# A change to a kernel

A Trainium2 kernel in raw Bass. Each change is traced through the code before it is run; then its result is given, and at the end why.

## The inputs

From the reference program:

~~~python
D_MODEL = 1024
BATCH = 1
SEQ = 256
DEPTH = 2
MEM_LEN = 256
MLA_HEADS = 8
MLA_NOPE = 64
MLA_ROPE = 32
MLA_V = 64
Q_LORA = 384
KV_LORA = 256
ROPE_THETA = 10000.0
Q_BLOCK = 128
HG_HEADS = 4
HG_KDIM = 128
HG_VDIM = 128
HG_CHUNK = 64
MEM_HEADS = 4
MEM_HDIM = 128
D_FF = 2816
N_BRANCH = 3
NORM_EPS = 1e-6
MLA_QK = MLA_NOPE + MLA_ROPE
HG_K = HG_HEADS * HG_KDIM
HG_V = HG_HEADS * HG_VDIM
MEM_W = MEM_HEADS * MEM_HDIM
IN_SPLITS = (Q_LORA, KV_LORA, MLA_ROPE, HG_K, HG_K, HG_V, HG_V, MEM_W, N_BRANCH * D_MODEL)
D_IN = sum(IN_SPLITS)
PLE_DIM = 256
NEG_INF = -1e30
NUM_BUCKETS = 32
MAX_DISTANCE = 128
A_HEADS = 4
A_HEAD_DIM = 64
A_QBLOCK = 128
B_HEADS = 8
B_GROUPS = 2
B_REP = B_HEADS // B_GROUPS
B_HEAD_DIM = 64
B_CMP_LEN = 32
B_CMP_STRIDE = 16
B_CMP_HIDDEN = 256
B_SEL_BLOCK = 64
B_SEL_TOPK = 16
B_WINDOW = 512
B_QBLOCK = 64
B_SEL_FORCE = 1e6
C_HEADS = 8
C_GROUPS = 2
C_REP = C_HEADS // C_GROUPS
C_HEAD_DIM = 64
C_WINDOW = 128
C_QBLOCK = 128
def setup_inputs(seed=0):
    out = dict(first_inputs(seed))
    for name, value in second_inputs(seed + 1).items():
        if name != "x":
            out[name + "_2"] = value
    return out
def setup_inputs(seed=0):
    import zlib
    import numpy as np
    out = dict(_drawn_inputs(seed))
    spreads = {}
    factors = {'ffn1_norm': 4.054,
     'mix_norm': 3.247,
     'q_lat_norm': 8.0,
     'kv_lat_norm': 8.0,
     'hg_out_norm': 6.089,
     'mem_norm': 8.0,
     'ffn2_norm': 4.488,
     'diff_subln_2': 2.749,
     'nsa_cmp_pos_2': 2.927,
     'swa_sinks_2': 8.0}
    for name, (base, spread) in spreads.items():
        noise = np.random.default_rng([zlib.crc32(name.encode()), seed]).standard_normal(out[name].shape)
        drawn = base * np.exp(spread * noise) if base else spread * noise
        out[name] = jnp.asarray(drawn.astype(out[name].dtype))
    for name, factor in factors.items():
        out[name] = (out[name] * factor).astype(out[name].dtype)
    return out
~~~

## The kernel

This version passes the check below. Parts that the changes do not touch are left out, as marked.

~~~python
import numpy as np
import concourse.bass as bass
from concourse import mybir
from concourse.alu_op_type import AluOpType as ALU
from contextlib import ExitStack
REGION_WORDS = 26420
TAIL = 24880
FP = mybir.dt.float32
FR = mybir.dt.float32r
I32 = mybir.dt.int32
ACT = mybir.ActivationFunctionType
AX = mybir.AxisListType
P = 128
T = 256
NT = T // P
D = 1024
DK = D // P
FF = 2816
FK = FF // P
DEPTH = 2
EPS = 1e-6
NEG = -1e30
MLA_H, NOPE, ROPE = 8, 64, 32
QK = NOPE + ROPE
Q_LORA, KV_LORA = 384, 256
HG_H, CHUNK = 4, 64
MEM_H = 4
LEVELS = 8
A_H = 4
N_CMP, CMP_STRIDE, CMP_LEN = 15, 16, 32
BUCKETS, BIAS_H = 32, 20
LAM_INIT = [0.8 - 0.6 * float(np.exp(-0.3 * l)) for l in range(DEPTH)]
TURN = (6.28125, 0.001934051513671875, 2.0 * float(np.pi) - 6.28125 - 0.001934051513671875)
BANKS = 8
BIAS_WRITES, BIAS_READS = 8, 4
# ... lines 36 to 42 stand in the diff
C_Q, C_KV, C_KR, C_HQ, C_HF, C_HI, C_HG, C_MQ, C_GATE = 0, 384, 640, 672, 1184, 1696, 2208, 2720, 3232
(D_AQ, D_AK, D_AV, D_BQ, D_BKC, D_BVC, D_BKS, D_BVS, D_BKW, D_BVW, D_BG, D_CQ, D_CK, D_CV,
 D_GATE) = (0, 512, 1024, 1536, 2048, 2176, 2304, 2432, 2560, 2688, 2816, 2840, 3352, 3480, 3608)
def blocks(qt):
    return min(N_CMP, ((qt + 1) * P - CMP_LEN) // CMP_STRIDE + 1)
class Tally:
    def __init__(self):
        self.n = {}
    def add(self, name, k=1):
        before = self.n.get(name, 0)
        self.n[name] = before + k
        return before
def constants():
    parts, at, n = [], {}, 0
    def put(name, a):
        nonlocal n
        full = np.zeros((P, a.shape[1]), np.float32)
        full[:a.shape[0]] = a
        parts.append(full)
        at[name] = n
        n += a.shape[1]
    put("ident", np.eye(P, dtype=np.float32))
    put("ones", np.ones((P, P), np.float32))
    s, t = np.arange(P)[:, None], np.arange(P)[None, :]
    put("pair0", (s == t).astype(np.float32))
    for l in range(LEVELS - 1):
        put(f"pair{l + 1}", ((s >> (l + 1) == t >> (l + 1)) & (s >> l & 1 == 0) & (t >> l & 1 == 1)).astype(np.float32))
    j = np.arange(2 * P)[None, :]
    put("causal", np.where(s - j + P >= 0, 0.0, NEG).astype(np.float32))
    swap = np.zeros((P, ROPE), np.float32)
    for i in range(ROPE // 2):
        swap[64 + ROPE // 2 + i, i] = -1.0
        swap[64 + i, ROPE // 2 + i] = 1.0
    put("swap", swap)
    freq = np.zeros((P, 1), np.float32)
    inv = (np.float32(10000.0) ** (-np.arange(0, ROPE, 2, dtype=np.float32) / np.float32(ROPE))).astype(np.float32)
    freq[64:96, 0] = np.concatenate([inv, inv])
    put("freq", freq)
    i = np.arange(2 * T)
    d = 255 - i
    m = np.maximum(d, 0)
    half = BUCKETS // 2
    large = half + (np.log(np.maximum(m, 1).astype(np.float32) / np.float32(half)) / np.float32(np.log(P / half))
                    * np.float32(BUCKETS - half)).astype(np.int32)
    bucket = np.where(m < half, m, np.minimum(large, BUCKETS - 1))
    hot = np.zeros((BUCKETS + 2, 2 * T), np.float32)
    hot[bucket, i] = 1.0
    hot[BUCKETS] = np.where(d < 0, NEG, 0.0)
    hot[BUCKETS + 1] = np.where((d >= P), NEG, 0.0)
    put("hot", hot)
    rows = np.zeros((2, BIAS_H), np.float32)
    rows[0] = 1.0
    rows[1, 12:] = 1.0
    mask_rows = np.zeros((P, BIAS_H), np.float32)
    mask_rows[BUCKETS:BUCKETS + 2] = rows
    put("mask_rows", mask_rows)
    put("eps", np.full((P, 1), EPS, np.float32))
    put("sees", (np.arange(P) >= CMP_LEN - 1).astype(np.float32)[:, None])
    return np.concatenate(parts, axis=1), at
def constant_places():
    return constants()[1]
VECS = {}
def pack_vectors(v):
    parts, n = [], 0
    def put(name, a):
        nonlocal n
        a = np.asarray(a, np.float32)
        full = np.zeros((P, a.shape[1]), np.float32)
        full[:a.shape[0]] = a
        parts.append(full)
        VECS[name] = n
        n += a.shape[1]
    def cols(a):
        return np.asarray(a).reshape(-1, P).T
    for l in range(DEPTH):
        for name in ("ffn1_norm", "mix_norm", "q_lat_norm", "kv_lat_norm", "hg_out_norm", "mem_norm", "ffn2_norm"):
            put(f"{name}{l}", cols(v[name][l]))
        for k in range(4):
            put(f"norm_g{l}{k}", cols(v["norm_g_2"][l, k]))
        put(f"subln{l}", cols(v["diff_subln_2"][l]))
# ... lines 123 to 131 left out
class Plan:
    def __init__(self):
# ... lines 134 to 138 left out
        self.place = []
        self.before = []
        self.after = []
# ... lines 142 to 147 left out
        self.words = []
# ... lines 149 to 162 left out
    def slab(self, last, dmas=1, split=False, words=SLOT, places=BASE, pooled=False):
        s = len(self.slab_last)
        place = min(places, key=self.free_at)
        before = self.latest[place]
        self.latest[place] = s
        self.place.append(place)
        self.before.append(before)
        self.after.append(self.idle_from[place])
# ... lines 171 to 173 left out
        self.words.append(words)
# ... lines 175 to 180 left out
    def slabs(self, name, per_slab, dmas=1, split=False, words=SLOT, places=BASE):
# ... lines 182 to 184 left out
        for n in per_slab:
            self.total += n
            self.slab(self.total - 1 if n else self.total, dmas, split, words, places)
# ... lines 188 to 239 left out
def make_plan():
    pl = Plan()
    def ffn(name, places, mixed=False):
# ... lines 243 to 245 left out
        for q in range(DK // 2):
            for t, kt in enumerate(PARTS):
# ... lines 248 to 250 left out
                pl.slabs(name + ".out", [2 if t == len(PARTS) - 1 else 0], split=True, words=kt * 256, places=over)
# ... lines 252 to 259 left out
    for l in range(DEPTH):
# ... lines 261 to 263 left out
        for i, (c, width, n) in enumerate(WIN1):
            pl.slabs(L + f"win{i}", [n], split=c != C_KR, words=DK * width, places=MIX if i > 2 else BASE)
# ... lines 266 to 269 left out
            if i >= PAIRS_AFTER:
                pl.products(L + f"pairs{i - PAIRS_AFTER}", 2)
        if l == 0:
            pl.products("bias", 1)
        pl.slabs(L + "uq", [4, 4], places=MIX)
        pl.products(L + f"pairs{LEVELS}", 1)
        pl.slabs(L + "uk", [8], places=MIX)
        pl.slabs(L + "uv", [2], places=MIX)
        pl.products(L + "swap", 5)
        pl.products(L + "hg.o", 2)
        pl.slabs(L + "hg.gate0", [2] * 2, split=True)
        pl.products(L + "hg.norm", 2)
        pl.slabs(L + "hg.gate1", [2] * 2, split=True)
        pl.slabs(L + "hg.out", [4, 4])
        attention(L + "mla", "mla")
        pl.products(L + "mem.norm", 1)
        pl.idle(3)
        pl.slabs(L + "mla.out", [4, 4], split=True, places=SIDE)
        pl.slabs(L + "mem.kv", [2] * 4, split=True, places=SIDE)
        pl.idle(5)
        attention(L + "mem", "mem", ENDS)
        pl.idle(4)
        pl.slabs(L + "mem.out", [4, 4], split=True, places=ENDS)
        pl.slabs(L + "wout", [2] * 2, places=FEED_1)
        pl.slabs(L + "wout", [2] * 2, split=True, places=FEED_1)
        ffn(L + "ffn2", FEED_1)
    for l in range(DEPTH):
        L = f"2.{l}."
        ffn(L + "ffn1", FEED_2, mixed=True)
        pl.idle(6, 7)
        for i, (kind, _, width, n) in enumerate(WIN2):
            places = MIX if i > 2 else BASE
            pl.slabs(L + f"win{i}", [n], dmas={"pairs": 4, "keys": 2, "values": 2}.get(kind, 1),
                     split=kind not in ("gate", "kv"), words=DK * width, places=places)
            if kind == "shift":
                pl.twice.append(len(pl.slab_last) - 1)
            if i == 0:
                pl.products(L + "mix.norm", 1)
            if i in CMP_AFTER:
                pl.slabs(L + f"cmp{CMP_AFTER[i]}", [1], places=MIX)
            if i in TURN_AFTER:
                pl.products(L + f"turn{TURN_AFTER.index(i)}", 1)
            if i == CMP2_AFTER:
                pl.slabs(L + "cmp.out", [2], dmas=2, places=MIX)
        attention(L + "A", "A")
        pl.products(L + "C.early0", 1)
        pl.products(L + "A.norm", 2)
        pl.slab_first[L + "C.early"] = len(pl.slab_last)
        pl.products(L + "C.early1", EARLY - 1)
        for m in range(0, EARLY - 1, 2):
            pl.slab(pl.first[L + "C.early1"] + m, split=True, pooled=True)
        pl.slabs(L + "A.out", [4, 4], split=True)
        attention(L + "B", "B")
        pl.idle(3)
        pl.slabs(L + "B.out", [4, 4], dmas=2, places=SIDE)
        attention(L + "C", "C", SIDE)
        pl.idle(4)
        pl.slabs(L + "C.out", [4, 4], dmas=2, places=SIDE)
        pl.slabs(L + "wout", [2] * 2, places=FEED_2)
        pl.slabs(L + "wout", [2] * 2, split=True, places=FEED_2)
        ffn(L + "ffn2", FEED_2)
        pl.slabs(L + "ple.p", [8], places=FEED_2)
        pl.products(L + "ple.norm", 1)
        pl.slabs(L + "ple.gate", [2] * 4, split=True, places=FEED_2)
    pl.products("2.final.norm", 1)
    return pl
def build(nc, w, vec_places, out, scratch_rows):
    pl = make_plan()
    first, slab_first = pl.first, pl.slab_first
    cst = constant_places()
    n_cst, n_vec = w["cst"].shape[1], w["vec"].shape[1]
    block1 = [f"1.{l}." for l in range(DEPTH)]
    block2 = [f"2.{l}." for l in range(DEPTH)]
    ctx = ExitStack()
    with ctx:
        def sb(name, shape, dt=FP):
            return ctx.enter_context(nc.sbuf_tensor(name, shape, dt))
        def sem(name):
            return ctx.enter_context(nc.semaphore(name))
        cst_sb = sb("cst_sb", [P, n_cst])
# ... lines 350 to 356 stand in the diff
            raw.append(sb(f"RAW{i}", [P, SLOT]))
            low.append(nc.alloc_sbuf_tensor_at(f"WL{i}", [P, SLOT], FR, offset=at))
            high.append(sb(f"WH{i}", [P, SLOT], FR))
        V = sb("V", [P, T])
        RSTD = sb("RSTD", [P, T])
        COS = sb("COS", [P, T])
        SIN = sb("SIN", [P, T])
        SILU = sb("SILU", [P, 2, T])
        TMP = sb("TMP", [P, 2, 512])
        LB = sb("LB", [P, 6, HG_H])
        LAM = sb("LAM", [P, 6, DEPTH])
        TAB = sb("TAB", [P, BIAS_H])
        RCOL = sb("RCOL", [P, NT])
# ... lines 370 to 375 stand in the diff
        def region(*shape):
            n = int(np.prod(shape))
            a = REGION[:, used[0]:used[0] + n]
            used[0] += n
            assert used[0] <= REGION_WORDS, used[0]
            if len(shape) == 2:
                return a.rearrange("p (a b) -> p a b", b=shape[1])
            if len(shape) == 3:
                return a.rearrange("p (a b c) -> p a b c", b=shape[1], c=shape[2])
            if len(shape) == 4:
                return a.rearrange("p (a b c d) -> p a b c d", b=shape[1], c=shape[2], d=shape[3])
            return a
        def overlay(name, shape, at, dt=FR):
            return nc.alloc_sbuf_tensor_at(name, shape, dt, offset=region_base + 4 * at)
        for i, at in OVERLAYS.items():
            raw.append(overlay(f"RAW{i}", [P, SLOT], at, FP))
            low.append(overlay(f"WL{i}", [P, SLOT], at))
            high.append(overlay(f"WH{i}", [P, SLOT], at + SLOT))
        HH, HL = overlay("HH", [P, FK, T], 0), overlay("HL", [P, FK, T], FK * T)
        OTH, OTL = overlay("OTH", [P, 4, T], 2 * DK * T), overlay("OTL", [P, 4, T], TAIL)
        MH, ML = overlay("MH", [P, DK, T], 5120), overlay("ML", [P, DK, T], 8192)
        NAH, NAL = overlay("NAH", [P, 4, T], 12336), overlay("NAL", [P, 4, T], 13360)
        MEMH, MEML = overlay("MEMH", [P, DK, T], TAIL - 2 * DK * T), overlay("MEML", [P, DK, T], TAIL - DK * T)
        HF = U[:, 0:2, :]
        ACC, SQX = U[:, DK - 1, :], U[:, DK - 2, :]
        ACC_2, SQX_2 = U[:, DK - 3, :], U[:, DK - 4, :]
        used[0] = 0
        GATE = region(DK, T)
        MRG = region(DK, T)
        OT = region(4, T)
        PT = region(3, 2, 512)
        S = region(3, 2, 2, 260)
        both = used[0]
        used[0] = both - 3 * 2 * 2 * 260 - 2 * 2 * 512
        MK, MV = region(4, T), region(NT, 512)
        used[0] = both - 2 * 2 * 2 * 260
        Z, HK = region(HG_H * T), region(HG_H * T)
        used[0] = both
        CQ, CKV = region(3, T), region(2, T)
        QH, KH = region(MLA_H, T), region(MLA_H, T)
        latent_at = used[0]
        VM = region(NT, 512)
        MQ = region(4, T)
        LAT = TMP[:, 1, T:2 * T]
        LATENT_SQ = REGION[:, latent_at:latent_at + 5 * T].rearrange("p (k t) -> p k t", t=T)
        memory_at = used[0]
        HQ, HGT, VH = region(HG_H, T), region(HG_H, T), region(NT, 512)
        MEM_SQ = REGION[:, memory_at:memory_at + DK * T].rearrange("p (k t) -> p k t", t=T)
        GS = region(HG_H * T)
        HG_SQ = GS.rearrange("p (k t) -> p k t", t=T)
        HX = region(2, HG_H * T)
        MEM = HX.rearrange("p a (b t) -> p (a b) t", t=T)
        assert used[0] == TAIL
        AT = region(HG_H, 3, P)
        RESET = REGION[:, used[0] - HG_H * 3 * P:used[0] - HG_H * 3 * P + HG_H * T]
        KR = SILU
        used[0] = both
        AQ, AK, AV = region(4, T), region(4, T), region(NT, 512)
        BQ, CQ2 = region(4, T), region(4, T)
        KC2, VC2 = region(2, T), region(2, T)
        BKS, BKW, CK2 = region(T), region(T), region(T)
        BV, CV2 = region(NT, 2 * P), region(NT, P)
        BVS, BVW = BV[:, :, 0:P], BV[:, :, P:2 * P]
        BG = region(NT, 24)
        BLK = region(16, 30)
        GY, HID, HID2 = region(2, 30), region(2, 30), region(2, 30)
        BLK2 = region(16, 30)
        KCMP, VCMP = region(16), region(2, 64)
        WIN = region(BIAS_H, T)
        CS = region(3, 2, 16)
        PLE = MRG
        PIN = region(2, T)
        ps = ctx.enter_context(nc.psum_tensor("ps", [P, BANKS, 512], FP))
        ROWS = sb("ROWS", [P, 512])
        product_done = sem("product_done")
        evicted = [sem(f"evicted{b}") for b in range(BANKS)]
        weights_in = [sem(f"weights_in{i}") for i in range(PLACES)]
        inputs_in = sem("inputs_in")
        constants_read = sem("constants_read")
        gains_in = sem("gains_in")
        x_in = [sem(f"x_in{i}") for i in range(2)]
        x_squared = sem("x_squared")
        mem_in = sem("mem_in")
        mem_step = sem("mem_step")
        mem_high = sem("mem_high")
        mem_low = sem("mem_low")
        layer_in = sem("layer_in")
        windows_in = sem("windows_in")
        scratch_out = sem("scratch_out")
        result_out = sem("result_out")
        setup_done = sem("setup_done")
        angle_ready = sem("angle_ready")
        rope_ready = sem("rope_ready")
        squares_ready = sem("squares_ready")
        sum_ready = sem("sum_ready")
        weights_high = sem("weights_high")
        weights_low = sem("weights_low")
        weights_low_pool = sem("weights_low_pool")
        early_opened = sem("early_opened")
        u_full = sem("u_full")
        u_high = sem("u_high")
        u_low = sem("u_low")
        hidden_high = sem("hidden_high")
        hidden_low = sem("hidden_low")
        hidden_full = sem("hidden_full")
        gate_done = sem("gate_done")
        ple_added = sem("ple_added")
        ple_opened = sem("ple_opened")
        part_read = sem("part_read")
        mean_ready = sem("mean_ready")
        rstd_ready = sem("rstd_ready")
        normed = sem("normed")
        hidden_ready = sem("hidden_ready")
        max_ready = sem("max_ready")
        exp_done = sem("exp_done")
        probs_ready = sem("probs_ready")
        merged_ready = sem("merged_ready")
        merged_high = sem("merged_high")
        merged_low = sem("merged_low")
        roped = sem("roped")
        hg_vec = sem("hg_vec")
        hg_act = sem("hg_act")
        pair_ready = sem("pair_ready")
        keys_ready = sem("keys_ready")
        hg_opened = sem("hg_opened")
        hg_scaled = sem("hg_scaled")
        pairs_summed = sem("pairs_summed")
        result_ready = sem("result_ready")
        blocks_ready = sem("blocks_ready")
        opened = sem("opened")
        gelu_vec = sem("gelu_vec")
        gelu_act = sem("gelu_act")
        vec_step = sem("vec_step")
        act_step = sem("act_step")
        block = ctx.enter_context(nc.Block())
        def sums(kind, i, b, keys):
            if kind == "B":
                return CS[:, i % 3, :, keys] if b == 0 else S[:, i % 3, b - 1, :, keys]
            return S[:, i % 3, 0, :, keys]
        def early_gate(m):
            return SILU[:, m, :] if m < 2 else PIN[:, m - 2, :]
        def hidden_rows(kv):
# ... lines 518 to 532 left out
        def wait_weights(eng, s):
            eng.wait_ge(weights_in[pl.place[s]], pl.slab_in[s])
        def slot(s, kt, width):
            return raw[pl.place[s]][:, 0:kt * width].rearrange("p (k n) -> p k n", n=width)
        def once(s, order, **n):
            return raw[pl.place[s]][:, SLOT // 2:SLOT].rearrange(order, **n)
# ... lines 539 to 542 left out
        def raw_ap(s):
            if s in pl.twice:
                return once(s, "p (b d) -> p b d", d=64).unsqueeze(2).broadcast_to([P, SLOT // P, 2, 64])
            return raw[pl.place[s]][:, 0:pl.words[s]]
# ... lines 547 to 551 left out
        def part_high(s):
            return high[pl.place[s]][:, 0:pl.words[s]]
        def part_low(s):
            return low[pl.place[s]][:, 0:pl.words[s]]
# ... lines 556 to 567 left out
        def _(sp):
# ... lines 569 to 585 left out
            def load(s, *pairs):
                room(s)
                for dst, src in pairs:
                    sp.dma_start(dst, src).then_inc(weights_in[pl.place[s]], 16)
# ... lines 590 to 733 left out
        def _(pe):
# ... lines 735 to 949 left out
            for l, L in enumerate(block1):
# ... lines 951 to 1053 left out
                halves(L + "mla.out", 4, (OTH, OTL), attention_numbers(first[L + "mla"], "mla")[3])
# ... lines 1055 to 1072 left out
                halves(L + "mem.out", 4, (OTH, OTL), attention_numbers(first[L + "mem"], "mem")[3])
                project_out(L + "wout")
                ffn(L + "ffn2")
            for l, L in enumerate(block2):
# ... lines 1077 to 1150 left out
                halves(L + "A.out", 4, (NAH, NAL), [])
# ... lines 1152 to 1154 left out
                def b_scores(i):
                    q = [BQ[64 * g:64 * g + 64, i // 2, i % 2 * P:(i % 2 + 1) * P] for g in range(2)]
# ... lines 1157 to 1170 left out
                attention(L + "C", "C",
                          lambda i: [[(CQ2[64 * g:64 * g + 64, i // 2, i % 2 * P:(i % 2 + 1) * P], CK2[64 * g:64 * g + 64, 0:(i % 2 + 1) * P])
# ... lines 1173 to 1517 left out
        def _(dve):
# ... lines 1519 to 1671 left out
            def attention(name, kind, scale, window=None, lam=None, sinks=None):
# ... lines 1673 to 1731 left out
                def outputs(i):
# ... lines 1733 to 1738 left out
                    if kind in ("mla", "mem"):
                        part = slice(2 * j, 2 * j + 2) if kind == "mem" else j
                        link(v_.tensor_copy(OTH[:, part, q], src))
                        v_.tensor_tensor(OTL[:, part, q], src, OTH[:, part, q].bitcast(FP), ALU.subtract).then_inc(evicted[o[i] % BANKS], 1)
# ... lines 1743 to 2044 left out
            for l, L in enumerate(block2):
# ... lines 2046 to 2083 left out
                for i, (kind, c, width, count) in enumerate(WIN2):
# ... lines 2085 to 2089 left out
                    if kind in ("tiles", "pairs"):
                        for c0, dst in ((D_CQ, CQ2), (D_BQ, BQ), (D_AK, AK), (D_AQ, AQ)):
# ... lines 2092 to 2134 left out
                link(v_.tensor_copy(NAH[:], OT))
                v_.tensor_tensor(NAL[:], OT, NAH[:].bitcast(FP), ALU.subtract).then_inc(normed, 1)
# ... lines 2137 to 2197 left out
~~~

## The check

Each version is built for the chip and then run in the instruction-level simulator with its race detector on. The run must end, and the outputs must be finite and agree with the reference within bounds. A version can fail by a data race, a semaphore race, a deadlock, NaN or inf, wrong values, a read of memory that it has not written, or a refusal by the build. The simulator fills memory that was never written with NaN and refuses most reads of bytes that still belong to an earlier tile.

## Change 1, to the kernel above

~~~diff
--- before.py
+++ after.py
@@ -36,7 +36,8 @@
 SLOT = 2048
 GAINS = 8
 BASE = (0, 1, 2)
-OVERLAYS = {3: 11312, 4: 15408, 5: 19504, 6: 0, 7: 4096}
+OVERLAYS = {3: 11344, 4: 15440, 5: 19536, 6: 16, 7: 4112}
+ROUND, MOVING, STILL = 512, 448, 0
 FEED_1, FEED_2, MIX, SIDE, ENDS = BASE + (3, 4, 5), BASE + (3, 4), BASE + (6, 7), BASE + (3,), BASE + (3, 5)
 PLACES = len(BASE) + len(OVERLAYS)
 PARTS = (8, 8, 6)
@@ -350,7 +351,13 @@
         vec_sb = sb("vec_sb", [P, n_vec])
         X = sb("X", [P, DK, T])
         U = sb("U", [P, DK, T])
+        def gap(name, place):
+            words = (place - (nc.sbuf_base + 31) // 32 * 32) % ROUND // 4
+            if words:
+                sb(name, [P, words])
+        gap("GAP_U", MOVING)
         UH, UL = sb("UH", [P, DK, T], FR), sb("UL", [P, DK, T], FR)
+        gap("GAP_W", STILL)
         raw, low, high = [], [], []
         for i in BASE:
             at = (nc.sbuf_base + 31) // 32 * 32
@@ -370,6 +377,7 @@
         JOINED = sb("JOINED", [P, 2, DK])
         MX = sb("MX", [P, 3, 3, 2])
         SUM = sb("SUM", [P, 3, 3, 2])
+        gap("GAP_R", MOVING)
         region_base = (nc.sbuf_base + 31) // 32 * 32
         REGION = sb("REGION", [P, REGION_WORDS])
         used = [0]
~~~

### Trace

1. Hunks in order.
 - Hunk 1 moves the overlays. Places 3, 4 and 5 rise 32 words and places 6 and 7 rise 16. It also adds `ROUND, MOVING, STILL`.
 - Hunk 2 adds `gap`, which pads before `UH`/`UL` to byte 448 modulo 512, and before the base slots to byte 0.
 - Hunk 3 pads before `REGION`. No semaphore, bank or loop changes.

2. Do the pads fit and hold? Each is below 512 bytes.
 - Constants are 2103 words, 8412 bytes. X, U, UH and UL are 32768. Three base raw/high pairs are 49152, since low is allocated at `offset=at`.
 - V, RSTD, COS and SIN are 4096; SILU 2048; TMP 4096; the small tensors about 440; REGION 105680; ROWS 2048. The sum is about 208740, plus padding and `vec_sb`.
 - The Trainium skill gives about 208 KiB usable, 212992 bytes. That leaves about 4250 bytes. The printed vector entries come to roughly 600 bytes and some entries are left out. Three pads add at most 1488. They probably fit, though the exact total cannot be formed. `region_base` is computed after the pad, so views and overlays move together. Nobody reads the pads.

3. New overlay extents, in words; each place takes 4096 (raw/low, then high).
 - Place 3: 11344–15440, high at 13392–15440.
 - Place 4: 15440–19536.
 - Place 5: 19536–23632.
 - Place 6: 16–4112.
 - Place 7: 4112–8208.
 None overlap one another, and all end below 26420. What lies in the newly covered edges?

4. Common part: GATE 0–2048, MRG to 4096, OT to 5120, PT to 8192, S to 11312, so `both` is 11312. Place 6 now reaches 16 words of OT, and place 7 reaches 16 words of S. MIX slabs precede the attention that writes S: `uv` ahead of `mla`, `cmp.out` ahead of `A`. An S write follows a score product that comes later than those slabs' products in the PE's order. The Trainium skill states that matmuls complete in program order. Z begins at 9232, clear of 8208. OT was already under place 7. No printed line shows a conflict here.

5. Block 1: CQ 11312, CKV 12080, QH 12592, KH 14640–16688. Place 3's new top, 15408–15440, is the start of KH head 3. `pl.idle(3)` follows `attention(L + "mla", "mla")`, when all of KH is spent. Place 4's new top is in HQ. Place 5's new top lies in HX, also covered by MEML at 22832–24880; `pl.idle(5)` follows `mem.kv`, the reader of MEML. HH and HL end at 11264, below 11344. Block 1 closes.

6. Block 2 starts again at 11312: AQ to 12336, AK to 13360, AV to 14384, BQ to 15408, CQ2 15408–16432. The old place 3 ended at 15408, exactly where CQ2 begins. The new one covers 15408–15440, which is `CQ2[:, 0, 0:32]`.

7. Is CQ2 alive while place 3 is in use? The plan reads `attention(L + "B", "B")`, `pl.idle(3)`, B.out with `places=SIDE`, `attention(L + "C", "C", SIDE)`, and only then `pl.idle(4)`. Place 3 is released once B ends, while C has yet to read CQ2. For i=0 the PE reads `CQ2[64*g:64*g+64, 0, 0:128]`, which includes those 32 columns. The idle point for place 3 does not wait for that read.

8. Which slab writes the top? B.out is unsplit, with 2048 words: raw 11344–13392, harmless. A split slab writes `part_high`, 13392–15440, and reaches CQ2. `attention` receives SIDE, so it evidently takes slabs of its own, but its body is left out. By `min(places, key=self.free_at)`, place 3, freed only at B's end, may well fall to a slab inside C. The gate slabs `hg.gate0` and `C.early`, printed elsewhere, are split. If that one is split as well, its high write and the PE's i=0 read are unordered: the load waits only for B's products. If the write lands first, 32 query rows are also wrong.

9. Remaining edges in block 2: place 4's top, 19504–19536, meets the end of BLK (19040–19520) and the head of GY, both used for compression before C. WIN starts at about 20324, above 19536, and FEED_2 omits place 5. NAH and NAL end at 14384 and are read by A.out, before `idle(3)`. These close.

10. The finding is the overlap of place 3's high half with live CQ2. The slabs inside attention C are unseen, so it is likely rather than certain. The expected first failure is a data race between the weight split and C's first score, with wrong values as the other outcome. Should C's slabs avoid place 3 or be unsplit, the version would pass.

Verdict before the run: it fails with a data race (chance of passing: 32 in 100).

### Result

The version failed with a data race.

~~~text
RaceCondition: Single-core race (core 0)
READ(REGION) without proper synchronization with prior op WRITE(WH3_54) which is Activation instruction #1000, but this READ is only synchronized with Activation instructions through #997.
Prior Instruction I-26378 : ACT Activation wait:S[weights_in3]>=608 out=[dt.float32r@WH3_54_set:[[2048, 128], [1, 2048]]] in=[dt.float32@RAW3_52_set:[[2048, 128], [1, 2048]], 0, 1, 0] func=ActivationFunctionType.Copy  update:S[weights_high]++1
Current Instruction I-16165 :  PE Matmult wait:S[evicted3]>=100 out=[dt.float32@ps_set+1536:[[4096, 128], [1, 128]]] in=[dt.float32@REGION_set+17968:[[26420, 64], [1, 128]], dt.float32@REGION_set+15408:[[26420, 64], [1, 128]]] start_tensor_calc=True stop_tensor_calc=True tile_size=(64, 128) tile_position=(0, 0)  update:S[product_done]++1
~~~

## Trying a fix

Step 8 found this: `WH3_54` is place 3's high half, 13392–15440, written by Activation #1000; the PE, synchronized through #997, reads `CQ2` at 15408 and `CK2` at 17968. `CQ2` must start where place 4 does, keeping place 3's new alignment.

~~~diff
--- before.py
+++ after.py
@@ -440,5 +440,7 @@
         used[0] = both
         AQ, AK, AV = region(4, T), region(4, T), region(NT, 512)
-        BQ, CQ2 = region(4, T), region(4, T)
+        BQ = region(4, T)
+        used[0] = OVERLAYS[4]
+        CQ2 = region(4, T)
         KC2, VC2 = region(2, T), region(2, T)
         BKS, BKW, CK2 = region(T), region(T), region(T)
~~~

`CQ2` becomes 15440–16464, beyond place 3. Everything from it through `PIN` rises 32 words, as places 3, 4 and 5 did, so `BLK` and `GY` regain their old relation to place 4's top. `PIN` ends at 26084, below 26420, and `NAH` and `NAL` stay put. The risk is a left-out line that depends on an address, or a later race in block 2 not yet reached. Both look small, so a pass is likely. Chance of passing: 88 in 100.

The patched version passed the check.

The pass confirms that starting `CQ2` at place 4's first word removes the race, and it bears out the forecast; the patched version was not run on a chip. This is a cure: no wait is added. `CQ2` need only start at or above 15440, where place 3 ends; place 4's first word is the lowest such start. The patch gives up 32 unused words of `REGION` in block 2; every changed overlay address and all three pads stay. The printed code shows no other place to mend.

## Why change 1 failed

The rule: a slab may write over region data only where the last read of that data is ordered before the write, and the point that releases the place is there to give that order. Before the change, place 3 ended exactly where `CQ2` began, and only that kept them apart, since `pl.idle(3)` precedes C.

On hardware the values could be wrong: the engines are independent, and the Trainium skill calls unsynchronised access to the same memory a real hazard. Query words can become weight bits.

The trace in hindsight. The forecast was right, and by the right cause. Steps 6 and 7 decided it, and they hold.

Step 10, "Should C's slabs avoid place 3 or be unsplit, the version would pass", does not follow: `pl.slabs(L + "wout", [2] * 2, split=True, places=FEED_2)` is printed, and FEED_2 contains place 3. Besides B.out, step 8 considered only slabs inside C, and the message does not name the slab that wrote. Its "the load waits only for B's products" is not supported either: `slab` also records the place's previous slab in `before`, so `room` may wait for that one too. The message shows that no such wait ordered the read.

Steps 7 and 8 leaned on the left-out bodies of `room`, which `load` calls, and of the plan's `attention`. The failing run settles that a split high write does reach CQ2 unordered, and that the build accepted the memory total of step 2. The pass of the patched version, which keeps the moved places 6 and 7, agrees with step 4 that their new edges bring no conflict.

To carry over. When overlay addresses shift, recompute both ends of each place against the region views, and for any newly covered view check that its last reader is ordered before the slab's write, as by the point that frees the place, and that its next writer is ordered after the slab's last reader; include later split slabs allowed there.
